# A change to a kernel

A Trainium2 kernel in Tile. Each change is traced through the code before it is run; then its result is given, and at the end why.

## The inputs

From the reference program:

~~~python
D_MODEL = 1024
BATCH = 1
SEQ = 1024
DEPTH = 1
N_NSA_HEADS = 8
NSA_KV_GROUPS = 2
NSA_HEAD_DIM = 64
CMP_LEN = 32
CMP_STRIDE = 16
CMP_HIDDEN = 256
SLC_BLOCK = 64
SLC_TOP_N = 16
WINDOW = 512
N_MLA_HEADS = 8
MLA_NOPE_DIM = 64
MLA_ROPE_DIM = 32
MLA_V_DIM = 64
MLA_Q_LORA = 256
MLA_KV_LORA = 128
ROPE_THETA = 10000.0
MIX_WIDTH = N_NSA_HEADS * NSA_HEAD_DIM + N_MLA_HEADS * MLA_V_DIM
D_FF = -(-8 * D_MODEL // (3 * 256)) * 256
D_PLE = 256
QBLK = 128
ALPHA = (2 * DEPTH) ** 0.25
BETA = (8 * DEPTH) ** -0.25
LN_EPS = 1e-5
RMS_EPS = 1e-6
NEG_INF = -1e30
FORCE_SCORE = 1e6
NSA_KV_W = NSA_KV_GROUPS * NSA_HEAD_DIM
IN_SPLITS = (N_NSA_HEADS * NSA_HEAD_DIM, NSA_KV_W, NSA_KV_W, NSA_KV_W, NSA_KV_W, NSA_KV_W, NSA_KV_W,
             3 * N_NSA_HEADS, MLA_Q_LORA, MLA_KV_LORA, MLA_ROPE_DIM)
D_IN = sum(IN_SPLITS)
kernel_name = 'hybrid_nsa_mla_deepnorm_block'
_first_inputs = setup_inputs
_narrow_inputs = setup_inputs
~~~

The reference program's inputs, by name, type and shape:

~~~text
x: float32 [1, 1024, 1024]
p: float32 [1, 1, 1024, 256]
w_in: float32 [1, 1024, 1720]
w_ck1: float32 [1, 2048, 256]
w_ck2: float32 [1, 256, 64]
pos_ck: float32 [1, 32, 64]
w_cv1: float32 [1, 2048, 256]
w_cv2: float32 [1, 256, 64]
pos_cv: float32 [1, 32, 64]
mla_q_norm: float32 [1, 256]
w_uq: float32 [1, 256, 768]
mla_kv_norm: float32 [1, 128]
w_ukv: float32 [1, 128, 1024]
w_out: float32 [1, 1024, 1024]
ln1_g: float32 [1, 1024]
ln1_b: float32 [1, 1024]
w_up: float32 [1, 1024, 5632]
w_down: float32 [1, 2816, 1024]
ln2_g: float32 [1, 1024]
ln2_b: float32 [1, 1024]
w_ple_gate: float32 [1, 1024, 1024]
w_ple: float32 [1, 256, 1024]
ln3_g: float32 [1, 1024]
ln3_b: float32 [1, 1024]
~~~

## The kernel

This version passes the check below. Parts that the changes do not touch are left out, as marked.

~~~python
import math
import numpy as np
import concourse.bass as bass
import concourse.tile as tile
from concourse import mybir
F32 = mybir.dt.float32
F32R = mybir.dt.float32r
AF = mybir.ActivationFunctionType
OP = mybir.AluOpType
PSUM = bass.MemoryType.PSUM
T = 1024
D = 1024
KT = D // 128
NB = T // 128
DH = 64
NCMP = 63
CSTEP = 16
HID = 256
WIN = 512
FF = 2816
NF = FF // 128
QL = 256
HM = 8
QKD = 96
ALPHA = 2.0 ** 0.25
LN_EPS = 1e-5
RMS_EPS = 1e-6
BIG = 1e33
LOWEST = 1e30
GELU_C = math.sqrt(2.0 / math.pi)
SLOTS = 43
HALVES = 8
PVLAG = 1
LAG = 1
SLOT = 64 + T
def f(ap):
    return ap.bitcast(F32)
def build(tc, A, out, dbg=None, stop=None):
    with tc.tile_pool(name="sb", bufs=1) as sb, tc.tile_pool(name="ps", bufs=1, space=PSUM) as ps_, tc.manual_schedule():
        body(tc, sb, ps_, A, out, dbg, stop)
def body(tc, sb, ps_, A, out, dbg, stop):
    nc = tc.nc
    pe, act, dve, pool = nc.tensor, nc.scalar, nc.vector, nc.gpsimd
    def dump(name, ap):
        if dbg is not None and name in dbg:
            nc.sync.dma_start(dbg[name], f(ap) if ap.dtype == F32R else ap)
    def slot(dt=F32, n=SLOT):
        return sb.tile([128, SLOT], dt, name="b", tag="b", bufs=SLOTS)[:, :n]
    def hslot(dt=F32, n=512):
        return sb.tile([128, 512], dt, name="h", tag="h", bufs=HALVES)[:, :n]
    def small(shape, tag, bufs, dt=F32):
        return sb.tile(shape, dt, name=tag, tag=tag, bufs=bufs)
    def bank():
        return ps_.tile([128, 512], F32, name="p", tag="p", bufs=8)
    def hi_lo(h, l, x, eng="act"):
        if eng == "act":
            act.activation(h, x, AF.Copy)
        else:
            pool.tensor_scalar(h, x, 1.0, 1.0, op0=OP.mult, op1=OP.mult)
        dve.tensor_sub(l, x, f(h))
    def mm3(ps, ah, al, bh, bl, start, stop):
        pe.matmul(ps, ah, bh, start=start, stop=False)
        pe.matmul(ps, ah, bl, start=False, stop=False)
        pe.matmul(ps, al, bh, start=False, stop=stop)
    def load_small(name, shape):
        t = sb.tile(shape, F32, name=name)
        nc.sync.dma_start(t, A[name])
        return t
    items = []
    for k in range(0, KT, 2):
        items += [(("x", k), A["xT"][k], T, "act"),
                  (("B", k), A["wB"][:, k:k + 2, :].rearrange("p k n -> p (k n)"), 768, "pool"),
                  (("x", k + 1), A["xT"][k + 1], T, "act")]
    for k in range(0, KT, 2):
        items.append((("A", k), A["wA"][:, k:k + 2, :].rearrange("p k n -> p (k n)"), 624, "pool"))
    def proj_item(ct):
        items.append((("T", ct), A["wT"][ct].rearrange("p k n -> p (k n)"), 1024, "pool"))
# ... lines 78 to 83 left out
    for nm in ("k", "v"):
        items.append(((nm, "2"), A[f"wc{nm}2"].rearrange("p k n -> p (k n)"), 256, "pool"))
    for ct in (5, 0, 1, 2, 3):
        proj_item(ct)
    for k in range(2):
        items.append((("uq", k), A["wuq"][:, k, :], 768, "pool"))
    items.append((("ukv", 0), A["wukv"], 1024, "pool"))
    for k in range(KT):
        items.append((("out", k), A["wout"][k], D, "pool"))
    for i in range(NF):
        items += [(("up", i, j), A["wup"][i, :, j, :], D, "pool") for j in range(2)]
        if i % 2 and i > 1:
            items[-1:-1] = [(("down", i - 3 + j), A["wdown"][i - 3 + j], D, "pool") for j in range(2)]
    items += [(("down", NF - 2 + j), A["wdown"][NF - 2 + j], D, "pool") for j in range(2)]
    for k in range(2):
        items.append((("p", k), A["pT"][k], T, "pool"))
        items.append((("ple", k), A["wple"][k], D, "pool"))
    for k in range(KT):
        items.append((("gate", k), A["wgate"][k], D, "pool"))
    where = {it[0]: i for i, it in enumerate(items)}
    assert len(where) == len(items)
    raw, parts = {}, {}
    at = {"dma": 0, "split": 0}
    def fetch(to):
        while at["dma"] < min(to, len(items)):
            key, src, n, eng = items[at["dma"]]
            raw[key] = slot(n=n)
            step = n if key[0] != "x" else 512
            for c in range(0, n, step):
                nc.sync.dma_start(raw[key][:, c:c + step], src[:, c:c + step])
            at["dma"] += 1
    def split(to):
        fetch(to)
        while at["split"] < min(to, len(items)):
            key, src, n, eng = items[at["split"]]
            r = raw.pop(key)
            h, l = slot(F32R, n), slot(F32R, n)
            step = n if key[0] != "x" else 512
            for c in range(0, n, step):
                hi_lo(h[:, c:c + step], l[:, c:c + step], r[:, c:c + step], eng)
            parts[key] = (h, l)
            at["split"] += 1
    def get(key, ahead=1, dma=3):
        i = where[key] + 1
        split(i + ahead)
        fetch(i + dma)
        return parts.pop(key)
    fetch(6)
    ident = sb.tile([128, 128], F32, name="ident")
    half = sb.tile([128, 1], F32, name="half")
    gate = sb.tile([128, NB, 24], F32, name="gate")
    kpe = sb.tile([128, NB, 32], F32, name="kpe")
    rstd = sb.tile([128, 2, NB, 2], F32, name="rstd")
    dve.memset(half, -0.5)
    X = {}
    def natural(tag, n, evac, first):
        banks = [bank() for _ in range(NB)]
        for kk in range(0, KT, 2):
            if first:
                X[kk] = get(("x", kk), 3, 9)
                X[kk + 1] = get(("x", kk + 1), 3, 9)
            wh, wl = get((tag, kk))
            for k in (kk, kk + 1):
                c = slice((k - kk) * n, (k - kk + 1) * n)
                for tb in range(NB):
                    ts = slice(tb * 128, tb * 128 + 128)
                    mm3(banks[tb][:, :n], X[k][0][:, ts], X[k][1][:, ts], wh[:, c], wl[:, c],
                        k == 0, k == KT - 1)
                    if k == KT - 1:
                        evac(tb, banks[tb])
    lat = [slot(n=768).rearrange("p (t n) -> p t n", t=2) for _ in range(NB // 2)]
    def evac_b(tb, ps):
        t = lat[tb // 2][:, tb % 2, :]
        if tb % 2:
            act.activation(t, ps[:, :384], AF.Copy)
        else:
            dve.tensor_copy(t, ps[:, :384])
    natural("B", 384, evac_b, True)
    nc.sync.dma_start(ident, A["ident"])
    cs = load_small("cs", [128, NB, 64])
    def rms():
        for tb in range(NB):
            sq = hslot(n=QL)
            t = lat[tb // 2][:, tb % 2, :]
            act.activation(sq, t[:, :QL], AF.Square, scale=1.0 / 16.0, accum_out=rstd[:, 0, tb, 0:1])
            act.activation(sq[:, :128], t[:, QL:], AF.Square, accum_out=rstd[:, 0, tb, 1:2])
        dve.tensor_scalar(rstd[:, 0, :, 0], rstd[:, 0, :, 0], 1.0, RMS_EPS, op0=OP.mult, op1=OP.add)
        dve.tensor_scalar(rstd[:, 0, :, 1], rstd[:, 0, :, 1], 1.0 / 128, RMS_EPS, op0=OP.mult, op1=OP.add)
        pool.tensor_tensor(rstd[:, 1, :, :], rstd[:, 0, :, :],
                           half.rearrange("p (a b) -> p a b", a=1).to_broadcast([128, NB, 2]), op=OP.pow)
    VV = [[slot(F32R, T).rearrange("p (t a d) -> p t a d", t=NB, a=2) for g in range(2)] for br in range(2)]
    def evac_a(tb, ps):
        for br in range(2):
            for g in range(2):
                v = ps[:, br * 128 + g * 64:br * 128 + g * 64 + 64]
                h, l = VV[br][g][:, tb, 0, :], VV[br][g][:, tb, 1, :]
                act.activation(h, v, AF.Copy)
                dve.tensor_sub(l, v, f(h))
        g = gate[:, tb, :]
        act.activation(g, ps[:, 288:312], AF.Exp, scale=-1.0)
        t = hslot(n=64).rearrange("p (a d) -> p a d", a=2)
        dve.tensor_mul(t[:, 0, :], ps[:, 256:288], cs[:, tb, :32])
        dve.tensor_mul(t[:, 1, :16], ps[:, 272:288], cs[:, tb, 32:48])
        dve.tensor_mul(t[:, 1, 16:], ps[:, 256:272], cs[:, tb, 48:])
        dve.tensor_add(kpe[:, tb, :], t[:, 0, :], t[:, 1, :])
        dve.tensor_scalar(g, g, 1.0, None, op0=OP.add)
        dve.reciprocal(g, g)
    natural("A", 312, evac_a, False)
    rms()
    QS = [None] * 8
    KS = [[None, None], [None, None]]
    KW = [[None, None], [None, None]]
    KC2 = [None, None]
    def evac_q(ct, hf, ps):
        ts = slice(hf * 512, hf * 512 + 512)
        for o in (0, 1):
            h = 2 * ct + o
            if hf == 0:
                QS[h] = slot(F32R, T)
            sc = -0.125 * 2.0 ** (h + 1)
            r = slice(64 * o, 64 * o + 64)
            r2 = slice(64 - 64 * o, 128 - 64 * o)
            act.activation(QS[h][r, ts], ps[r, :], AF.Copy, scale=sc)
            dve.scalar_tensor_tensor(QS[h][r2, ts], ps[r, :], sc, f(QS[h][r, ts]),
                                     op0=OP.mult, op1=OP.subtract)
    def evac_k(K, off):
        def go(ct, hf, ps):
            ts = slice(off + hf * 512, off + hf * 512 + 512)
            for g in (0, 1):
                if hf == 0:
                    K[g] = [slot(F32R, off + T), slot(F32R, off + T)]
                r = slice(64 * g, 64 * g + 64)
                r2 = slice(64 - 64 * g, 128 - 64 * g)
                h, l = K[g]
                act.activation(h[r, ts], ps[r, :], AF.Copy)
                dve.tensor_sub(l[r, ts], ps[r, :], f(h[r, ts]))
                act.activation(h[r2, ts], ps[r, :], AF.Copy)
                dve.tensor_sub(l[r2, ts], ps[r, :], f(h[r, ts]))
        return go
    def evac_c(i):
        def go(ct, hf, ps):
            if hf == 0:
                KC2[i] = slot(n=T).rearrange("p (g u) -> p g u", g=2)
            us = slice(hf * 256, hf * 256 + 256)
            for g in (0, 1):
                src = ps[64 * g:64 * g + 64, :].rearrange("p (u two) -> p two u", two=2)
                for par in (0, 1):
                    dst = KC2[i][64 * par:64 * par + 64, g, us]
                    if par:
                        dve.tensor_copy(dst, src[:, par, :])
                    else:
                        act.activation(dst, src[:, par, :], AF.Copy)
        return go
    def proj_t(ct, evac):
        wh, wl = get(("T", ct))
        for hf in range(2):
            ps = bank()
            ts = slice(hf * 512, hf * 512 + 512)
            for k in range(KT):
                c = slice(k * 128, k * 128 + 128)
                mm3(ps, wh[:, c], wl[:, c], X[k][0][:, ts], X[k][1][:, ts], k == 0, k == KT - 1)
            evac(ct, hf, ps)
    N2 = 2 * NCMP
    cpos = [load_small(n, [128, CSTEP]) for n in ("posk", "posv")]
    VC = sb.tile([64, 2, 2, DH], F32R, name="VC")
# ... lines 249 to 262 left out
    def comp_mm(i):
        ph = [bank(), bank()]
# ... lines 265 to 277 left out
        return ph
    def comp_act(ph):
        gl, hh, hl = slot(n=256), slot(F32R, 256), slot(F32R, 256)
        gl4 = gl.rearrange("p (m g c) -> p m g c", m=2, g=2)
# ... lines 282 to 300 left out
    hv = comp_act(phv)
    proj_t(4, evac_k(KS, 64))
    (hh, hl), (w2h, w2l) = hk, get(("k", "2"))
    pk = bank()
    for m in range(2):
        s = slice(m * 128, m * 128 + 128)
        mm3(pk[:, :128], w2h[:, s], w2l[:, s], hh[:, s], hl[:, s], m == 0, m == 1)
    for g in range(2):
        act.activation(KS[g][0][:, :64], pk[:, g * 64:g * 64 + 64], AF.Copy)
        dve.tensor_sub(KS[g][1][:, :64], pk[:, g * 64:g * 64 + 64], f(KS[g][0][:, :64]))
    (hh, hl), (w2h, w2l) = hv, get(("v", "2"))
    pv = bank()
    for g in range(2):
        for m in range(2):
            a = slice(m * 128 + g * 64, m * 128 + g * 64 + 64)
            b = slice(m * 128, m * 128 + 64)
            mm3(pv[:64, g * 64:g * 64 + 64], hh[:, a], hl[:, a], w2h[:, b], w2l[:, b], m == 0, m == 1)
    for g in range(2):
        act.activation(VC[:, g, 0, :], pv[:64, g * 64:g * 64 + 64], AF.Copy)
        dve.tensor_sub(VC[:, g, 1, :], pv[:64, g * 64:g * 64 + 64], f(VC[:, g, 0, :]))
    proj_t(5, evac_k(KW, 0))
    Ds = slot(n=T)
    nc.sync.dma_start(Ds, A["Ds"])
    Dw = load_small("Dw", [128, 128])
    Dc = load_small("Dc", [128, 120])
    for ct in range(4):
        proj_t(ct, evac_q)
    X.clear()
    MX = {}
    def mix_tile(part, tb):
        if (part, tb // 2) not in MX:
            MX[part, tb // 2] = slot(n=T).rearrange("p (t k q) -> p t k q", t=2, k=4)
        return MX[part, tb // 2][:, tb % 2]
    def scores(W, n, terms, segs, st):
        nch = -(-n // 512)
        step = (-(-n // nch) + 1) // 2 * 2
        seen = set()
        for c in range(nch):
            a0, a1 = c * step, min(n, (c + 1) * step)
            ps = bank()
            for i, (q, k) in enumerate(terms):
                pe.matmul(ps[:, :a1 - a0], q, k[:, a0:a1], start=i == 0, stop=i == len(terms) - 1)
            for (c0, c1, bias, scale, m) in segs:
                b0, b1 = max(a0, c0), min(a1, c1)
                if b0 >= b1:
                    continue
                init = st[:, m:m + 1] if m in seen else LOWEST
                seen.add(m)
                dve.tensor_tensor_reduce(out=W[:, b0:b1], in0=ps[:, b0 - a0:b1 - a0],
                                         in1=bias[:, b0 - c0:b1 - c0], op0=OP.add, op1=OP.min,
                                         scale=scale, scalar=init, accum_out=st[:, m:m + 1])
    class Unit:
        def __init__(self, n, segs, gates, guard, qk):
            self.n, self.segs, self.gates, self.guard, self._qk = n, segs, gates, guard, qk
        def qk(self):
            self.st = small([128, 6], "st", 24)
            self.W = slot(n=self.n)
            self._qk(self)
        def ex(self):
            k, st = len(self.segs), self.st
            for m, (c0, c1) in enumerate(self.segs):
                act.activation(self.W[:, c0:c1], self.W[:, c0:c1], AF.Exp, bias=st[:, m:m + 1], scale=-1.0,
                               accum_out=st[:, k + m:k + m + 1])
        def sm(self):
            k, st = len(self.segs), self.st
            if self.guard:
                dve.tensor_scalar(st[:, k:k + 1], st[:, k:k + 1], 1e-30, None, op0=OP.max)
            dve.reciprocal(st[:, 2 * k:3 * k], st[:, k:2 * k])
            for m, (c0, c1) in enumerate(self.segs):
                pool.tensor_scalar(self.W[:, c0:c1], self.W[:, c0:c1], st[:, 2 * k + m:2 * k + m + 1],
                                   self.gates[m], op0=OP.mult, op1=OP.mult)
    def nsa_unit(g, hh, qb, br):
        h = 4 * g + hh
        slope = 2.0 ** -(h + 1)
        k0 = max(0, qb - 4)
        n = 64 + 128 * (qb + 1) if br == 0 else 128 * (qb + 1 - k0)
        gt = gate[:, qb, 3 * h:3 * h + 3]
        def qk(u):
            q = QS[h][:, qb * 128:qb * 128 + 128]
            if br == 0:
                scores(u.W, n, [(q, KS[g][0]), (q, KS[g][1])],
                       [(0, 64, Dc[:, 56 - 8 * qb:120 - 8 * qb], slope, 0),
                        (64, n, Ds[:, T - 128 * (qb + 1):], slope, 1)], u.st)
            elif qb < 4:
                scores(u.W, n, [(q, KW[g][0]), (q, KW[g][1])],
                       [(0, n, Ds[:, T - n:], slope, 0)], u.st)
            else:
                scores(u.W, n, [(q, KW[g][0][:, k0 * 128:]), (q, KW[g][1][:, k0 * 128:])],
                       [(0, 128, Dw, slope, 0), (128, n, Ds[:, T - n + 128:], slope, 0)], u.st)
        if br == 0:
            return Unit(n, [(0, 64), (64, n)], [gt[:, 0:1], gt[:, 1:2]], qb == 0, qk)
        return Unit(n, [(0, n)], [gt[:, 2:3]], False, qk)
    class Group:
        def __init__(self, units, steps, first, fin):
            self.units, self.steps, self.first, self.fin = units, steps, first, fin
    state = {}
    held = []
    def tr(G, s):
        col, rows, u0, v = G.steps[s]
        pt = bank()
        th, tl = hslot(F32R), hslot(F32R)
        for i in range(u0, 4):
            pe.transpose(pt[:rows, i * 128:i * 128 + 128], G.units[i].W[:, col:col + rows], ident)
        c = slice(u0 * 128, 512)
        act.activation(th[:rows, c], pt[:rows, c], AF.Copy)
        dve.tensor_sub(tl[:rows, c], pt[:rows, c], f(th[:rows, c]))
        held.append((G, s, th, tl))
    def pvm():
        G, s, th, tl = held.pop(0)
# ... lines 410 to 423 left out
    def slices(G, nsl):
        n = len(G.steps)
        def sl(a, b):
            def go():
                for s in range(a, b):
                    tr(G, s)
                    while len(held) > PVLAG:
                        pvm()
            return go
        cut = [round(i * n / nsl) for i in range(nsl + 1)]
        return [sl(a, b) for a, b in zip(cut[:-1], cut[1:])]
    def fold(ps):
        t = hslot()[:64, :]
        act.activation(t, ps[64:128, :], AF.Copy)
        return t
    def nsa_fin(g, qb):
        def go(ps):
            t = fold(ps)
            pv4 = ps[:64, :].rearrange("p (a b q) -> p b a q", a=2, b=2)
            t4 = t.rearrange("p (a b q) -> p b a q", a=2, b=2)
            M = mix_tile(0, qb)
            for o in range(2):
                dve.tensor_add(M[64 * o:64 * o + 64, 2 * g:2 * g + 2, :], pv4[:, o], t4[:, o])
        return go
    def mla_fin(h, q0):
        def go(ps):
            t = fold(ps)
            r = slice(64 * (h % 2), 64 * (h % 2) + 64)
            for i in range(0, 4, 2):
                mix_tile(1, q0 + i)
                c = slice(i * 128, i * 128 + 256)
                dve.tensor_add(MX[1, (q0 + i) // 2][r, :, h // 2, :],
                               ps[:64, c].rearrange("p (t q) -> p t q", t=2),
                               t[:, c].rearrange("p (t q) -> p t q", t=2))
        return go
    M = {}
    SC = QKD ** -0.5
    def lat_weights():
        M["wuq"] = [get(("uq", k), 0, 2 - k) for k in range(2)]
        M["gq"] = load_small("gq", [128, 2])
        M["gkv"] = load_small("gkv", [128, 1])
        M["cT"] = (slot(F32R, T), slot(F32R, T))
    def lat_a(tb):
        def go():
            t = lat[tb // 2][:, tb % 2, :]
            pool.tensor_scalar(t[:, :QL], t[:, :QL], rstd[:, 1, tb, 0:1], 1.0, op0=OP.mult, op1=OP.mult)
            pool.tensor_scalar(t[:, QL:], t[:, QL:], rstd[:, 1, tb, 1:2], 1.0, op0=OP.mult, op1=OP.mult)
        return go
    def lat_b(tb):
        def go():
            t = lat[tb // 2][:, tb % 2, :]
            ts = slice(tb * 128, tb * 128 + 128)
            pt = bank()
            for k in range(3):
                pe.transpose(pt[:, k * 128:k * 128 + 128], t[:, k * 128:k * 128 + 128], ident)
            qh, ql = [hslot(F32R, 256).rearrange("p (k n) -> p k n", k=2) for _ in range(2)]
            ch, cl = M["cT"]
            for (h, l, p, g) in ((qh[:, 0, :], ql[:, 0, :], pt[:, :128], M["gq"][:, 0:1]),
                                 (qh[:, 1, :], ql[:, 1, :], pt[:, 128:256], M["gq"][:, 1:2]),
                                 (ch[:, ts], cl[:, ts], pt[:, 256:384], M["gkv"][:, 0:1])):
                act.activation(h, p, AF.Copy, scale=g)
                dve.scalar_tensor_tensor(l, p, g, f(h), op0=OP.mult, op1=OP.subtract)
            M["qc", tb] = qh, ql
        return go
    def lat_c(tb):
        def go():
            qh, ql = M.pop(("qc", tb))
            c4 = cs[:, tb, :].rearrange("p (o d) -> p o d", o=1)
            for i in range(2):
                if tb % 2 == 0:
                    M["qn", i, tb // 2] = slot(n=768).rearrange("p (t h d) -> p t h d", t=2, h=4)
                qn = M["qn", i, tb // 2][:, tb % 2]
                pq = bank()
                for k in range(2):
                    wh, wl = M["wuq"][k]
                    c = slice(i * 384, i * 384 + 384)
                    mm3(pq[:, :384], qh[:, k, :], ql[:, k, :], wh[:, c], wl[:, c], k == 0, k == 1)
                act.activation(qn.rearrange("p h d -> p (h d)"), pq[:, :384], AF.Copy, scale=-SC)
                t = hslot(n=256).rearrange("p (a h d) -> p a h d", a=2, h=4)
                dve.tensor_mul(t[:, 0, :, :], qn[:, :, 64:], c4[:, :, :32].to_broadcast([128, 4, 32]))
                dve.tensor_mul(t[:, 1, :, :16], qn[:, :, 80:], c4[:, :, 32:48].to_broadcast([128, 4, 16]))
                dve.tensor_mul(t[:, 1, :, 16:], qn[:, :, 64:80], c4[:, :, 48:].to_broadcast([128, 4, 16]))
                dve.tensor_add(qn[:, :, 64:], t[:, 0, :, :], t[:, 1, :, :])
            if tb == NB - 1:
                M.pop("wuq")
                lat.clear()
        return go
    def lat_pe():
        M["wkv"] = get(("ukv", 0), 0, 0)
        M["tri"] = slot(n=WIN + 128)
        nc.sync.dma_start(M["tri"], A["tri"])
        M["k"] = [(slot(F32R, T), slot(F32R, T)) for _ in range(2)]
        for hf in range(2):
            pt = bank()
            for i in range(4):
                pe.transpose(pt[:32, i * 128:i * 128 + 128], kpe[:, 4 * hf + i, :], ident)
            ts = slice(hf * 512, hf * 512 + 512)
            (h0, l0), (h1, l1) = M["k"]
            act.activation(h0[64:96, ts], pt[:32, :], AF.Copy)
            dve.tensor_sub(l0[64:96, ts], pt[:32, :], f(h0[64:96, ts]))
            act.activation(h1[64:96, ts], pt[:32, :], AF.Copy)
            dve.tensor_sub(l1[64:96, ts], pt[:32, :], f(h0[64:96, ts]))
    def lat_v(b, tb):
        def go():
            if tb % 2 == 0:
                M["v", b, tb // 2] = slot(F32R, T).rearrange("p (t h a d) -> p t h a d", t=2, h=4, a=2)
            V = M["v", b, tb // 2]
            ts = slice(tb * 128, tb * 128 + 128)
            c = slice(512 + b * 256, 768 + b * 256)
            (wh, wl), (ch, cl) = M["wkv"], M["cT"]
            p = bank()
            mm3(p[:, :256], ch[:, ts], cl[:, ts], wh[:, c], wl[:, c], True, True)
            p4 = p[:, :256].rearrange("p (h d) -> p h d", h=4)
            act.activation(V[:, tb % 2, :, 0, :], p4, AF.Copy)
            dve.tensor_sub(V[:, tb % 2, :, 1, :], p4, f(V[:, tb % 2, :, 0, :]))
        return go
    def lat_k(h):
        def go():
            (wh, wl), (ch, cl) = M["wkv"], M["cT"]
            c = slice(h * 64, h * 64 + 64)
            kh, kl = M["k"][h % 2]
            for hf in range(2):
                ts = slice(hf * 512, hf * 512 + 512)
                p = bank()
                mm3(p[:64, :], wh[:, c], wl[:, c], ch[:, ts], cl[:, ts], True, True)
                act.activation(kh[:64, ts], p[:64, :], AF.Copy)
                dve.tensor_sub(kl[:64, ts], p[:64, :], f(kh[:64, ts]))
        return go
    def lat_q(h):
        def go():
            M["q", h] = (slot(F32R, T), slot(F32R, T))
            qh, ql = M["q", h]
            for hf in range(2):
                p = bank()
                for i in range(4):
                    tb = 4 * hf + i
                    pe.transpose(p[:QKD, i * 128:i * 128 + 128],
                                 M["qn", h // 4, tb // 2][:, tb % 2, h % 4, :], ident)
                ts = slice(hf * 512, hf * 512 + 512)
                act.activation(qh[:QKD, ts], p[:QKD, :], AF.Copy)
                dve.tensor_sub(ql[:QKD, ts], p[:QKD, :], f(qh[:QKD, ts]))
        return go
    def mla_unit(h, qb):
        n = 128 * (qb + 1)
        def qk(u):
            (qh, ql), (kh, kl) = M["q", h], M["k"][h % 2]
            qs = slice(qb * 128, qb * 128 + 128)
            terms = [(qh[:QKD, qs], kh[:QKD, :]), (ql[:QKD, qs], kh[:QKD, :]), (qh[:QKD, qs], kl[:QKD, :])]
            tri = M["tri"]
            segs = []
            if n > 512:
                segs.append((0, n - 512, tri[:, :n - 512], 1.0, 0))
            w = min(n, 512)
            segs.append((n - w, n, tri[:, WIN + 128 - w:], 1.0, 0))
            scores(u.W, n, terms, segs, u.st)
        return Unit(n, [(0, n)], [1.0], False, qk)
    def pipeline(groups, hooks):
        pend = []
        t = 0
        prev = None
        for gi, G in enumerate(groups):
            for i, u in enumerate(G.units):
                u.qk()
                if prev is not None:
                    prev.sm()
                for hk in hooks.get((gi, i), []):
                    hk()
                while pend and pend[0][0] <= t:
                    pend.pop(0)[1]()
                u.ex()
                prev = u
                t += 1
            for k, s in enumerate(slices(G, 4)):
                pend.append((t + LAG + k, s))
        prev.sm()
        while pend:
            pend.pop(0)[1]()
        while held:
            pvm()
    groups = []
    for g in range(2):
        for qb in range(NB):
            for br in range(2):
                units = [nsa_unit(g, hh, qb, br) for hh in range(4)]
                def val(br, g, kb):
                    return lambda: VV[br][g][:, kb, :, :].rearrange("p a d -> p (a d)")
                if br == 0:
                    steps = [(64 + 128 * kb, 128, 0, val(0, g, kb)) for kb in range(qb + 1)]
                    steps.append((0, 64, 0, lambda g=g: VC[:, g, :, :].rearrange("p a d -> p (a d)")))
                    groups.append(Group(units, steps, True, None))
                else:
                    k0 = max(0, qb - 4)
                    steps = [(128 * (kb - k0), 128, 0, val(1, g, kb)) for kb in range(k0, qb + 1)]
                    groups.append(Group(units, steps, False, nsa_fin(g, qb)))
    hooks = {}
    def hook(gi, i, fn):
        hooks.setdefault((gi, i), []).append(fn)
    def lv(h, kb):
        return lambda: M["v", h // 4, kb // 2][:, kb % 2, h % 4, :, :].rearrange("p a d -> p (a d)")
    NG = len(groups)
    hook(16, 0, lat_weights)
    for tb in range(NB):
        hook(17 + tb, 0, lat_a(tb))
        hook(17 + tb, 2, lat_b(tb))
        hook(18 + tb, 0, lat_c(tb))
    hook(27, 0, lat_pe)
    hook(29, 0, lat_k(0))
    hook(30, 0, lat_q(0))
    for tb in range(NB):
        hook(NG + tb // 4, tb % 4, lat_v(0, tb))
        hook(NG + 6 + tb // 4, tb % 4, lat_v(1, tb))
    for h in range(HM):
        if h:
            hook(NG + 2 * h - 1, 0, lat_k(h))
            hook(NG + 2 * h - 1, 2, lat_q(h))
        for q0 in (0, 4):
            steps = [(kb * 128, 128, max(0, kb - q0), lv(h, kb)) for kb in range(q0 + 4)]
            groups.append(Group([mla_unit(h, q0 + i) for i in range(4)], steps, True, mla_fin(h, q0)))
    if stop == 1:
        groups = groups[:NG]
    pipeline(groups, hooks)
    M.clear()
    if stop == 1 or stop == 2:
        for part in range(stop):
            for tb in range(NB):
                dump(f"MX{part}{tb}", mix_tile(part, tb))
        return
    def layer_norm(x, gb):
        g, b = gb
        s = small([128, 16], "ls", 4)
        for i in range(2):
            dve.bn_stats(s[:, 6 * i:6 * i + 6], x[:, i * 512:i * 512 + 512])
        dve.bn_aggr(s[:, 12:14], s[:, :12])
        dve.tensor_scalar(s[:, 14:15], s[:, 13:14], LN_EPS, None, op0=OP.add)
        pool.tensor_tensor(s[:, 15:16], s[:, 14:15], half, op=OP.pow)
        dve.tensor_scalar(x, x, s[:, 12:13], s[:, 15:16], op0=OP.subtract, op1=OP.mult)
        dve.tensor_mul(x, x, g)
        dve.tensor_add(x, x, b)
    def load_ln(i):
        r = []
        for n in (f"ln{i}_g", f"ln{i}_b"):
            t = slot(n=D)
            a = A[n]
            nc.sync.dma_start(t, bass.AP(tensor=a.tensor, offset=a.offset, ap=[[0, 128], [1, D]]))
            r.append(t)
        return r
    ln = load_ln(1)
    WO = [get(("out", k), 0, 2) for k in range(KT)]
    acc = [None] * NB
    X1, XR, MH = {}, {}, {}
    def out_load(tb):
        XR[tb] = slot(n=D)
        nc.sync.dma_start(XR[tb], A["x"][tb * 128:tb * 128 + 128, :])
    def out_split(tb):
        mh, ml = slot(F32R, T), slot(F32R, T)
        for part in range(2):
            c = slice(part * 512, part * 512 + 512)
            hi_lo(mh[:, c], ml[:, c], mix_tile(part, tb).rearrange("p k q -> p (k q)"))
        MH[tb] = mh, ml
    def out_proj(tb):
        mh, ml = MH.pop(tb)
        xr = XR.pop(tb)
        acc[tb] = slot(n=D)
        for c in range(2):
            p = bank()
            cs_ = slice(c * 512, c * 512 + 512)
            for k in range(KT):
                ks = slice(k * 128, k * 128 + 128)
                mm3(p, mh[:, ks], ml[:, ks], WO[k][0][:, cs_], WO[k][1][:, cs_], k == 0, k == KT - 1)
            dve.scalar_tensor_tensor(acc[tb][:, cs_], xr[:, cs_], ALPHA, p, op0=OP.mult, op1=OP.add)
        layer_norm(acc[tb], ln)
    def tr_x1(tb):
# ... lines 696 to 699 left out
        for b in range(2):
            p = bank()
            for i in range(4):
                k = 4 * b + i
                pe.transpose(p[:, i * 128:i * 128 + 128], acc[tb][:, k * 128:k * 128 + 128], ident)
            for j in range(2):
                h, l = [a[:, :, q * 128:q * 128 + 128] for a in X1[hf, 2 * b + j]]
                src = p[:, j * 256:j * 256 + 256].rearrange("p (k t) -> p k t", k=2)
                act.activation(h, src, AF.Copy)
                dve.tensor_sub(l, src, f(h))
    out_load(0)
    out_load(1)
    out_split(0)
    for tb in range(NB):
        if tb + 2 < NB:
            out_load(tb + 2)
        if tb + 1 < NB:
            out_split(tb + 1)
        out_proj(tb)
        if 2 <= tb < 6:
            tr_x1(tb - 2)
    WO = None
    if stop == 3:
        for tb in range(NB):
            dump(f"X1{tb}", acc[tb])
        return
    H = {}
    def ffn_up(i, between=None):
        hh, hl = slot(F32R, T), slot(F32R, T)
        p = {}
        m = {}
        w = [None, None]
        order = [(0, 0), (0, 1), (1, 0), (1, 1)] if between is None else [(0, 0), (1, 0), (0, 1), (1, 1)]
        for n, (j, hf) in enumerate(order):
            if w[j] is None:
                w[j] = get(("up", i, j))
            p[j, hf] = bank()
            for k in range(KT):
                xh, xl = [a[:, k % 2, :] for a in X1[hf, k // 2]]
                c = slice(k * 128, k * 128 + 128)
                mm3(p[j, hf], w[j][0][:, c], w[j][1][:, c], xh, xl, k == 0, k == KT - 1)
            ts = slice(hf * 512, hf * 512 + 512)
            if j == 0:
                m[hf] = hslot()
                act.activation(m[hf], p[j, hf], AF.Silu)
            else:
                dve.tensor_mul(m[hf], m[hf], p[j, hf])
                hi_lo(hh[:, ts], hl[:, ts], m[hf], "act")
            if between is not None and n < 2:
                between(n)
        H[i] = (hh, hl)
    def ffn_down(fs, after):
        wd = {i: get(("down", i)) for i in fs}
        for tb in range(NB):
# ... lines 754 to 779 left out
    def after2(tb):
        layer_norm(acc[tb], ln2)
    def tr_x2(tb):
        h, l = slot(F32R, T), slot(F32R, T)
        for b in range(2):
            p = bank()
            for i in range(4):
                k = 4 * b + i
                pe.transpose(p[:, i * 128:i * 128 + 128], acc[tb][:, k * 128:k * 128 + 128], ident)
            c = slice(b * 512, b * 512 + 512)
            act.activation(h[:, c], p, AF.Copy)
            dve.tensor_sub(l[:, c], p, f(h[:, c]))
        X2[tb] = (h, l)
    def ple(tb):
        ts = slice(tb * 128, tb * 128 + 128)
        xh, xl = X2.pop(tb)
        for c in range(2):
            cs_ = slice(c * 512, c * 512 + 512)
            g = bank()
            for k in range(KT):
                ks = slice(k * 128, k * 128 + 128)
                mm3(g, xh[:, ks], xl[:, ks], WG[k][0][:, cs_], WG[k][1][:, cs_], k == 0, k == KT - 1)
            p = bank()
            for k in range(2):
                mm3(p, PT[k][0][:, ts], PT[k][1][:, ts], WP[k][0][:, cs_], WP[k][1][:, cs_], k == 0, k == 1)
            m = hslot()
            act.activation(m, g, AF.Sigmoid)
            dve.tensor_mul(m, m, p)
            dve.scalar_tensor_tensor(acc[tb][:, cs_], acc[tb][:, cs_], ALPHA, m, op0=OP.mult, op1=OP.add)
        layer_norm(acc[tb], ln3)
        nc.sync.dma_start(out[tb * 128:tb * 128 + 128, :], acc[tb])
    ffn_down([NF - 2, NF - 1], after2)
    PT, WP = [None] * 2, [None] * 2
# ... lines 813 to 815 left out
    WG = [get(("gate", k)) for k in range(KT)]
    tr_x2(0)
    tr_x2(1)
    for tb in range(NB):
        ple(tb)
        if tb + 2 < NB:
            tr_x2(tb + 2)
def consts():
    o = {"ident": np.eye(128, dtype=np.float32)}
    inv = (np.float32(10000.0) ** (-np.arange(16, dtype=np.float32) / np.float32(16))).astype(np.float32)
    ang = (np.arange(T, dtype=np.float32)[:, None] * inv[None, :]).astype(np.float64)
    co, si = np.cos(ang).astype(np.float32), np.sin(ang).astype(np.float32)
    cs = np.concatenate([co, co, -si, si], -1)
    o["cs"] = np.ascontiguousarray(cs.reshape(NB, 128, 64).transpose(1, 0, 2))
    i = np.arange(128)[:, None]
    d = i + 896 - np.arange(T)[None, :]
    o["Ds"] = np.where(d >= 0, d, BIG).astype(np.float32)
    d = i + WIN - np.arange(WIN + 128)[None, :]
    o["Dw"] = np.where(d < WIN, d, BIG).astype(np.float32)[:, :128]
    o["tri"] = np.where(d >= 0, 0.0, BIG).astype(np.float32)
    d = i + 896 - 31 - 16 * np.arange(120)[None, :]
    o["Dc"] = np.where(d >= 0, d, BIG).astype(np.float32)
    return o
def layouts(I):
    c = np.ascontiguousarray
    x, w = I["x"][0], I["w_in"][0]
    o = {}
    o["x"] = c(x)
    o["xT"] = c(x.T.reshape(KT, 128, T))
    wk = w.reshape(KT, 128, -1)
    off = [0, 512, 640, 768, 896, 1024, 1152, 1280, 1304, 1560, 1688, 1720]
    q, kc, vc, ks, vs, kw, vw, gl, cq, ckv, kpe = [wk[:, :, a:b] for a, b in zip(off[:-1], off[1:])]
    o["wT"] = c(np.stack([q[:, :, i * 128:i * 128 + 128] for i in range(4)] + [ks, kw, kc, vc]).transpose(0, 2, 1, 3))
    o["wA"] = c(np.concatenate([vs, vw, kpe, gl], -1).transpose(1, 0, 2))
    o["wB"] = c(np.concatenate([cq, ckv], -1).transpose(1, 0, 2))
    for n, m in (("posk", "pos_ck"), ("posv", "pos_cv")):
        o[n] = c(I[m][0].reshape(CSTEP, 128).T)
# ... lines 853 to 873 left out
def kernel(**inputs):
    import concourse.bacc as bacc
    from concourse.bass_utils import run_bass_kernel_spmd
    arrays = layouts({k: np.asarray(v) for k, v in inputs.items()})
    nc = bacc.Bacc("TRN2", target_bir_lowering=False, num_devices=1)
    A = {n: nc.dram_tensor("in_" + n, a.shape, mybir.dt.from_np(a.dtype), kind="ExternalInput").ap()
         for n, a in arrays.items()}
    out = nc.dram_tensor("out", (T, D), F32, kind="ExternalOutput").ap()
    with tile.TileContext(nc) as tc:
        build(tc, A, out)
    r = run_bass_kernel_spmd(nc, [{"in_" + n: a for n, a in arrays.items()}], core_ids=[0])
    return r.results[0]["out"].reshape(1, T, D)
~~~

## The check

Each version is built for the chip and then run in the instruction-level simulator with its race detector on. The run must end, and the outputs must be finite and agree with the reference within bounds. A version can fail by a data race, a semaphore race, a deadlock, NaN or inf, wrong values, a read of memory that it has not written, or a refusal by the build. The simulator fills memory that was never written with NaN and refuses most reads of bytes that still belong to an earlier tile. Tile gives a tile its slot at its first write; tiles of one tag take their slots in the order in which the code first writes them, while other ready work may be reordered; a deadlock over slots is found when the kernel is built. The race detector takes semaphore waits and drains, with what follows from them, as order. Queue order serves between TensorE's matmuls and transposes, except in the row-tile case below; on another engine it does not order a compute instruction's write after an earlier compute instruction's read, whatever the distance. It also counts as data races, when nothing orders them, two engines on one PSUM bank and 32-partition quadrant, reads included; two matmuls from different row tiles of one tiling mode into one bank and quadrant; and two Pool instructions in which different Q7 cores both read or both write the same 16 partitions, the cores being counted from each operand's start partition. A wait on an engine's compute instruction covers its earlier compute instructions. Most reads of SBUF or PSUM bytes last written under another tensor's name are refused, padding included.

## Change 1, to the kernel above

~~~diff
--- before.py
+++ after.py
@@ -30,15 +30,15 @@
 GELU_C = math.sqrt(2.0 / math.pi)
 SLOTS = 43
 HALVES = 8
-PVLAG = 1
-LAG = 1
+PVLAG = 2
+LAG = 2
 SLOT = 64 + T
 def f(ap):
     return ap.bitcast(F32)
 def build(tc, A, out, dbg=None, stop=None):
-    with tc.tile_pool(name="sb", bufs=1) as sb, tc.tile_pool(name="ps", bufs=1, space=PSUM) as ps_, tc.manual_schedule():
-        body(tc, sb, ps_, A, out, dbg, stop)
-def body(tc, sb, ps_, A, out, dbg, stop):
+    with tc.tile_pool(name="sb", bufs=1) as sb, tc.manual_schedule():
+        body(tc, sb, A, out, dbg, stop)
+def body(tc, sb, A, out, dbg, stop):
     nc = tc.nc
     pe, act, dve, pool = nc.tensor, nc.scalar, nc.vector, nc.gpsimd
     def dump(name, ap):
@@ -50,8 +50,17 @@
         return sb.tile([128, 512], dt, name="h", tag="h", bufs=HALVES)[:, :n]
     def small(shape, tag, bufs, dt=F32):
         return sb.tile(shape, dt, name=tag, tag=tag, bufs=bufs)
+    psum = {}
+    def banks_of(n):
+        if psum:
+            psum["pool"].release()
+            psum.clear()
+        if n:
+            psum["pool"] = tc.alloc_tile_pool(name="ps", bufs=1, space=PSUM, reuse_waits="tile")
+            psum["n"] = n
     def bank():
-        return ps_.tile([128, 512], F32, name="p", tag="p", bufs=8)
+        return psum["pool"].tile([128, 512], F32, name="p", tag="p", bufs=psum["n"])
+    banks_of(8)
     def hi_lo(h, l, x, eng="act"):
         if eng == "act":
             act.activation(h, x, AF.Copy)
@@ -171,25 +180,26 @@
         dve.tensor_scalar(rstd[:, 0, :, 1], rstd[:, 0, :, 1], 1.0 / 128, RMS_EPS, op0=OP.mult, op1=OP.add)
         pool.tensor_tensor(rstd[:, 1, :, :], rstd[:, 0, :, :],
                            half.rearrange("p (a b) -> p a b", a=1).to_broadcast([128, NB, 2]), op=OP.pow)
-    VV = [[slot(F32R, T).rearrange("p (t a d) -> p t a d", t=NB, a=2) for g in range(2)] for br in range(2)]
+    VV = [[slot(F32R, T).rearrange("p (t b a d) -> p t b a d", t=4, b=2, a=2) for _ in range(2)] for g in range(2)]
+    kg = hslot().rearrange("p (t n) -> p t n", t=NB)
     def evac_a(tb, ps):
-        for br in range(2):
-            for g in range(2):
-                v = ps[:, br * 128 + g * 64:br * 128 + g * 64 + 64]
-                h, l = VV[br][g][:, tb, 0, :], VV[br][g][:, tb, 1, :]
-                act.activation(h, v, AF.Copy)
-                dve.tensor_sub(l, v, f(h))
-        g = gate[:, tb, :]
-        act.activation(g, ps[:, 288:312], AF.Exp, scale=-1.0)
-        t = hslot(n=64).rearrange("p (a d) -> p a d", a=2)
-        dve.tensor_mul(t[:, 0, :], ps[:, 256:288], cs[:, tb, :32])
-        dve.tensor_mul(t[:, 1, :16], ps[:, 272:288], cs[:, tb, 32:48])
-        dve.tensor_mul(t[:, 1, 16:], ps[:, 256:272], cs[:, tb, 48:])
-        dve.tensor_add(kpe[:, tb, :], t[:, 0, :], t[:, 1, :])
-        dve.tensor_scalar(g, g, 1.0, None, op0=OP.add)
-        dve.reciprocal(g, g)
+        v = ps[:, :256].rearrange("p (b g d) -> p b g d", b=2, g=2)
+        V = [VV[g][tb // 4][:, tb % 4] for g in range(2)]
+        for g in range(2):
+            act.activation(V[g][:, :, 0, :], v[:, :, g, :], AF.Copy)
+        act.activation(kg[:, tb, :56], ps[:, 256:312], AF.Copy)
+        for g in range(2):
+            dve.tensor_sub(V[g][:, :, 1, :], v[:, :, g, :], f(V[g][:, :, 0, :]))
     natural("A", 312, evac_a, False)
-    rms()
+    def gates_rope():
+        act.activation(gate, kg[:, :, 32:56], AF.Exp, scale=-1.0)
+        t = hslot().rearrange("p (a t d) -> p a t d", a=2, t=NB)
+        dve.tensor_mul(t[:, 0, :, :], kg[:, :, :32], cs[:, :, :32])
+        dve.tensor_mul(t[:, 1, :, :16], kg[:, :, 16:32], cs[:, :, 32:48])
+        dve.tensor_mul(t[:, 1, :, 16:], kg[:, :, :16], cs[:, :, 48:])
+        dve.tensor_add(kpe, t[:, 0, :, :], t[:, 1, :, :])
+        dve.tensor_scalar(gate, gate, 1.0, None, op0=OP.add)
+        dve.reciprocal(gate, gate)
     QS = [None] * 8
     KS = [[None, None], [None, None]]
     KW = [[None, None], [None, None]]
@@ -319,36 +329,51 @@
         act.activation(VC[:, g, 0, :], pv[:64, g * 64:g * 64 + 64], AF.Copy)
         dve.tensor_sub(VC[:, g, 1, :], pv[:64, g * 64:g * 64 + 64], f(VC[:, g, 0, :]))
     proj_t(5, evac_k(KW, 0))
+    gates_rope()
+    rms()
     Ds = slot(n=T)
     nc.sync.dma_start(Ds, A["Ds"])
-    Dw = load_small("Dw", [128, 128])
+    Dw = slot(n=WIN + 128)
+    nc.sync.dma_start(Dw, A["Dw"])
     Dc = load_small("Dc", [128, 120])
     for ct in range(4):
         proj_t(ct, evac_q)
     X.clear()
+    banks_of(4)
     MX = {}
     def mix_tile(part, tb):
         if (part, tb // 2) not in MX:
             MX[part, tb // 2] = slot(n=T).rearrange("p (t k q) -> p t k q", t=2, k=4)
         return MX[part, tb // 2][:, tb % 2]
-    def scores(W, n, terms, segs, st):
-        nch = -(-n // 512)
-        step = (-(-n // nch) + 1) // 2 * 2
-        seen = set()
+    def fused(W, ps, bias, scale, m):
+        dve.tensor_tensor_reduce(out=W, in0=ps, in1=bias, op0=OP.add, op1=OP.min, scale=scale, scalar=LOWEST,
+                                 accum_out=m)
+    def qk_mm(ps, terms, c0, c1):
+        for i, (q, k) in enumerate(terms):
+            pe.matmul(ps, q, k[:, c0:c1], start=i == 0, stop=i == len(terms) - 1)
+    def scores(W, n, terms, head, bias, scale, st, hbias=None):
+        S = psum["pool"].tile([128, 2, 512], F32, name="s", tag="s", bufs=2)
+        nch = 1 if head + n <= 512 else 2
+        w = n // nch
+        if head + w > 512:
+            pc = bank()
+            qk_mm(pc[:, :head], terms, 0, head)
+            ph, off = pc[:, :head], 0
+        else:
+            ph, off = S[:, 0, :head], head
         for c in range(nch):
-            a0, a1 = c * step, min(n, (c + 1) * step)
-            ps = bank()
-            for i, (q, k) in enumerate(terms):
-                pe.matmul(ps[:, :a1 - a0], q, k[:, a0:a1], start=i == 0, stop=i == len(terms) - 1)
-            for (c0, c1, bias, scale, m) in segs:
-                b0, b1 = max(a0, c0), min(a1, c1)
-                if b0 >= b1:
-                    continue
-                init = st[:, m:m + 1] if m in seen else LOWEST
-                seen.add(m)
-                dve.tensor_tensor_reduce(out=W[:, b0:b1], in0=ps[:, b0 - a0:b1 - a0],
-                                         in1=bias[:, b0 - c0:b1 - c0], op0=OP.add, op1=OP.min,
-                                         scale=scale, scalar=init, accum_out=st[:, m:m + 1])
+            if c == 0 and off:
+                qk_mm(S[:, 0, :off + w], terms, 0, head + w)
+            else:
+                qk_mm(S[:, c, off:off + w], terms, head + c * w, head + c * w + w)
+        if head:
+            fused(W[:, :head], ph, hbias, scale, st[:, 0:1])
+        m = st[:, 1:2] if head else st[:, 0:1]
+        if nch == 1:
+            fused(W[:, head:head + n], S[:, 0, off:off + w], bias, scale, m)
+        else:
+            fused(W[:, head:head + n].rearrange("p (c w) -> p c w", c=2), S[:, :, off:off + w],
+                  bias.rearrange("p (c w) -> p c w", c=2), scale, m)
     class Unit:
         def __init__(self, n, segs, gates, guard, qk):
             self.n, self.segs, self.gates, self.guard, self._qk = n, segs, gates, guard, qk
@@ -378,15 +403,11 @@
         def qk(u):
             q = QS[h][:, qb * 128:qb * 128 + 128]
             if br == 0:
-                scores(u.W, n, [(q, KS[g][0]), (q, KS[g][1])],
-                       [(0, 64, Dc[:, 56 - 8 * qb:120 - 8 * qb], slope, 0),
-                        (64, n, Ds[:, T - 128 * (qb + 1):], slope, 1)], u.st)
-            elif qb < 4:
-                scores(u.W, n, [(q, KW[g][0]), (q, KW[g][1])],
-                       [(0, n, Ds[:, T - n:], slope, 0)], u.st)
+                scores(u.W, n - 64, [(q, KS[g][0]), (q, KS[g][1])], 64, Ds[:, T - 128 * (qb + 1):], slope, u.st,
+                       Dc[:, 56 - 8 * qb:120 - 8 * qb])
             else:
-                scores(u.W, n, [(q, KW[g][0][:, k0 * 128:]), (q, KW[g][1][:, k0 * 128:])],
-                       [(0, 128, Dw, slope, 0), (128, n, Ds[:, T - n + 128:], slope, 0)], u.st)
+                scores(u.W, n, [(q, KW[g][0][:, k0 * 128:]), (q, KW[g][1][:, k0 * 128:])], 0,
+                       Dw[:, WIN + 128 - n:], slope, u.st)
         if br == 0:
             return Unit(n, [(0, 64), (64, n)], [gt[:, 0:1], gt[:, 1:2]], qb == 0, qk)
         return Unit(n, [(0, n)], [gt[:, 2:3]], False, qk)
@@ -510,7 +531,7 @@
         return go
     def lat_pe():
         M["wkv"] = get(("ukv", 0), 0, 0)
-        M["tri"] = slot(n=WIN + 128)
+        M["tri"] = slot(n=T)
         nc.sync.dma_start(M["tri"], A["tri"])
         M["k"] = [(slot(F32R, T), slot(F32R, T)) for _ in range(2)]
         for hf in range(2):
@@ -569,13 +590,7 @@
             (qh, ql), (kh, kl) = M["q", h], M["k"][h % 2]
             qs = slice(qb * 128, qb * 128 + 128)
             terms = [(qh[:QKD, qs], kh[:QKD, :]), (ql[:QKD, qs], kh[:QKD, :]), (qh[:QKD, qs], kl[:QKD, :])]
-            tri = M["tri"]
-            segs = []
-            if n > 512:
-                segs.append((0, n - 512, tri[:, :n - 512], 1.0, 0))
-            w = min(n, 512)
-            segs.append((n - w, n, tri[:, WIN + 128 - w:], 1.0, 0))
-            scores(u.W, n, terms, segs, u.st)
+            scores(u.W, n, terms, 0, M["tri"][:, T - n:], 1.0, u.st)
         return Unit(n, [(0, n)], [1.0], False, qk)
     def pipeline(groups, hooks):
         pend = []
@@ -606,7 +621,7 @@
             for br in range(2):
                 units = [nsa_unit(g, hh, qb, br) for hh in range(4)]
                 def val(br, g, kb):
-                    return lambda: VV[br][g][:, kb, :, :].rearrange("p a d -> p (a d)")
+                    return lambda: VV[g][kb // 4][:, kb % 4, br, :, :].rearrange("p a d -> p (a d)")
                 if br == 0:
                     steps = [(64 + 128 * kb, 128, 0, val(0, g, kb)) for kb in range(qb + 1)]
                     steps.append((0, 64, 0, lambda g=g: VC[:, g, :, :].rearrange("p a d -> p (a d)")))
@@ -643,10 +658,12 @@
         groups = groups[:NG]
     pipeline(groups, hooks)
     M.clear()
+    banks_of(8)
     if stop == 1 or stop == 2:
         for part in range(stop):
             for tb in range(NB):
                 dump(f"MX{part}{tb}", mix_tile(part, tb))
+        banks_of(0)
         return
     def layer_norm(x, gb):
         g, b = gb
@@ -722,6 +739,7 @@
     if stop == 3:
         for tb in range(NB):
             dump(f"X1{tb}", acc[tb])
+        banks_of(0)
         return
     H = {}
     def ffn_up(i, between=None):
@@ -820,6 +838,7 @@
         ple(tb)
         if tb + 2 < NB:
             tr_x2(tb + 2)
+    banks_of(0)
 def consts():
     o = {"ident": np.eye(128, dtype=np.float32)}
     inv = (np.float32(10000.0) ** (-np.arange(16, dtype=np.float32) / np.float32(16))).astype(np.float32)
@@ -831,7 +850,8 @@
     d = i + 896 - np.arange(T)[None, :]
     o["Ds"] = np.where(d >= 0, d, BIG).astype(np.float32)
     d = i + WIN - np.arange(WIN + 128)[None, :]
-    o["Dw"] = np.where(d < WIN, d, BIG).astype(np.float32)[:, :128]
+    o["Dw"] = np.where((d >= 0) & (d < WIN), d, BIG).astype(np.float32)
+    d = i + 896 - np.arange(T)[None, :]
     o["tri"] = np.where(d >= 0, 0.0, BIG).astype(np.float32)
     d = i + 896 - 31 - 16 * np.arange(120)[None, :]
     o["Dc"] = np.where(d >= 0, d, BIG).astype(np.float32)
~~~

### Trace

**Step 1. Hunks.**
- `PVLAG`, `LAG` go from 1 to 2: life of tag "h" tiles in `held`, and of `W` tiles of tag "b".
- The PSUM pool becomes re-openable: `banks_of(8)`, `banks_of(4)` for attention plus tag "s", `banks_of(8)` again, `banks_of(0)` at each exit.
- `VV` is regrouped as `VV[g][tb // 4]`; the new `kg` is an "h" tile; `gates_rope()` batches gate and rope work after `proj_t(5, ...)`; `rms()` moves there too.
- `Dw` goes from its own [128, 128] tile to `slot(n=WIN + 128)`, tag "b".
- `scores` is rewritten with a two-bank tile `S` and one fused reduce; its callers and the `tri`/`Dw` constants follow.
- `SLOTS = 43` and `HALVES = 8` stay.

**Step 2. PSUM space and the bank bound.** In attention, tag "p" has 4 banks and tag "s" 2 × [128, 2, 512] F32, 2 × 4 KiB, so 4 banks: 8 in all, as the 16 KiB allow. Does any matmul cross a bank? With `head=64, n=128`: `nch=1`, `w=128`, columns 0:192. With `n=896`: `nch=2`, `w=448`, `head + w = 512`, which is not above 512; the first matmul takes `S[:, 0, :512]` and the second `S[:, 1, 64:512]`. With `n=1024`: `w=512`, `head + w = 576`, so the head goes to `pc` and each half fills one bank. With `head=0, n=640`: `w=320`. Every output stays inside one bank; closed.

**Step 3. Fused reduce.** Are two PSUM inputs read? `in0` is PSUM; `in1` is `Ds`, `Dw`, `Dc` or `tri`, all SBUF. For `n=640`, `Dw[:, 0:640]` has `d = i + 512 - j`, with both bounds now masked. For `n=128`, `Dw[:, 512:640]` has `d = i - j`. `tri[:, T - n:]` at `n=128` starts at 896, giving `d = i - j`. The masks agree with the old ones, and each segment is reduced once from `LOWEST`.

**Step 4. `evac_a`, `kg`, `gates_rope`.** `kg` is 8 × 64 columns; columns 0:56 are written per `tb`, and only 0:56 are read (0:32 and 32:56). `t` is 2 × 8 × 32 = 512, all written before the add. `gate` and `kpe` are written before attention, `rstd` before `lat_a` at group 17. `kg` holds one "h" tile through the compression phase, whose lines are partly left out; nothing is concluded there. For `VV`, writer index `tb // 4, tb % 4` and reader `kb // 4, kb % 4, br` agree.

**Step 5. Tag "h" under `PVLAG = 2`.** Before a `tr`, `held` has 2 pairs, 4 tiles; the new pair makes 6. `qh`, `ql` from `lat_b` live until `lat_c`, making 8 of 8. The fold tile comes after a pair has been popped. This fits exactly.

**Step 6. `W` tiles under `LAG = 2`.** A group that ends at count t has slices at t+2 to t+5. In an iteration the order is `u.qk()`, hooks, pending slices. The `W` of a group is read up to its last slice, so 10 `W` tiles can be live, against 9 before. Does tag "b", with 43, still hold? `Dw` also takes one more.

**Step 7. Early count, t=57 (group 14).** `lat` 4, `VV` 4, `QS` 8, `KS` 4, `KW` 4, `Ds` and `Dw` 2, `uq0` split plus two raw items 4, `MX` 3, `W` 48 to 57 is 10. The sum is 43, just enough.

**Step 8. `lat_pe`, group 27.** `VV[1]` 2, `QS` 4, `KS[1]` 2, `KW[1]` 2, `Ds` and `Dw` 2, `MX` 4, `cT` 2, `qn` 2 × 4 = 8, `ukv` 2, `tri` 1, `M["k"]` 4: 33. `lat` and `wuq` are finished. With 10 `W` at t=109 the sum is 43 again.

**Step 9. `hook(30, 0, lat_q(0))`, t=120.** Group 30 is g=1, qb=7, br=0. Its first `u.qk()` has written `W` 120. Group 28 (t=112 to 115) ended at 116, so its slices are due at 118, 119, 120 and 121. The hook comes before the slice of 120, so `W` 112 to 120, 9 tiles, are live. The base is still 33: `KS[1]` is read through t=123, `QS[4..7]`, `KW[1]` and `Dw` in group 31, `qn` by later `lat_q`, `MX` by `out_split`. That makes 42.

`M["q", h] = (slot(F32R, T), slot(F32R, T))` needs two more: 44 against 43. `qh` takes the last one; `ql`, first written by `dve.tensor_sub(ql[:QKD, ts], ...)`, has none. The old code gives 32 + 9 + 2 = 43 at this very point, which agrees with `SLOTS` and checks the count.

**Step 10. Can a later release feed `ql`?** The nearest release is group 28's `W`, after the slice at 121. Its transposes need "p" banks: `lat_q` holds two (hf 0 and hf 1, both read by the blocked `tensor_sub` sequence), the PV accumulator is expected to hold one (`pvm` is partly left out), and the first `tr` of slice 120 holds the fourth until `dve.tensor_sub(tl...)`, which stands behind `ql` on VectorE. The Trainium skill's overview of TensorE and VectorE queues gives VectorE as strict FIFO. The second `tr` then has no bank, and `pvm` needs `tl`. The context is `tc.manual_schedule()`, so the written order per engine is taken to stand; a reordering of VectorE work past `ql` is the only way out, and no printed line provides one. The cycle is: `ql` waits for `W` 112 to 115, their transposes wait for banks, the banks wait for VectorE behind `ql`.

**Step 11. Remaining places.** At the MLA groups, group 38: `MX` 8, `cT` 2, `qn` 4, `ukv` 2, `tri` 1, `k` 4, `q` 2, `v` 8, `W` up to 10: 41, fits. Pool re-opening with `reuse_waits="tile"` has tiles wait on earlier ones; no printed line shows an unordered access.

**Step 12. Weighing.** Values, masks, banks and "h" tiles hold up. The slot count at `lat_q(0)` is one over, from the `Dw` slot, while the longer lag keeps group 28's last transposes beyond that hook. This is independent of timing and is met when the kernel is built. The forecast is a deadlock over the slots of tag "b"; the residual doubt is how freely the manual order may be shifted.

Verdict before the run: it deadlocks (chance of passing: 13 in 100).

### Result

The version deadlocked.

~~~text
DeadlockException: Deadlock detected!
Tile b_4880 (needed by I-4887, InstTensorTensor from kernel.py::585) is waiting for a slot of tag 'b' (without tag= or offset=, a tile's tag is its name) of pool 'sb' (bufs=43); all of that tag's slots are held by b_1171, b_1172, b_1287, b_1288, b_1361, b_1363, b_1530, b_1533, b_1596, b_1599, b_1858, b_2177, b_2597, b_3095, b_3150, b_3151, b_3375, b_3389, b_3594, b_3608, b_3822, b_3836, b_4078, b_4092, b_412, b_413, b_4472, b_4473, b_4476, b_4478, b_4479, b_4480, b_4481, b_4617, b_4641, b_4677, b_4702, b_4727, b_4773, b_4795, b_4832, b_4866, b_4879.
Tile p_4906 (needed by I-4909, InstMatmult from kernel.py::424) is waiting for a slot of tag 'p' (without tag= or offset=, a tile's tag is its name) of pool 'ps' (bufs=4); all of that tag's slots are held by p_4850, p_4881, p_4888, p_4895.
If the tiles on a line above must be live at the same time, raise bufs= for their tag or give some of them another tag.
  line 902, in kernel: with tile.TileContext(nc) as tc:
~~~

## Trying a fix

Steps 9 and 10 found this: `b_4880` is `ql` of `lat_q(0)`, needed by I-4887, its `tensor_sub`. The 43 holders are the base of 33, `W` 112 to 120 (`b_4617` to `b_4866`) and `qh`, `b_4879`. The blocked bank is `p_4906`.

~~~diff
--- before.py
+++ after.py
@@ -644,5 +644,5 @@
     hook(27, 0, lat_pe)
     hook(29, 0, lat_k(0))
-    hook(30, 0, lat_q(0))
+    hook(31, 0, lat_q(0))
     for tb in range(NB):
         hook(NG + tb // 4, tb % 4, lat_v(0, tb))
~~~

At t=124 `KS[1]`, `QS[4]` and `Ds` have had their last reads, so the base is 29; with `W` 116 to 124 and the new pair, 40 of 43. Group 32 is the first reader. Without the pair, t=121 needs 33 + 10 = 43, exactly full. The MLA peaks recount to at most 41. Banks and "h" tiles are used as before. The remaining risk is a race or wrong value in the reopened PSUM pool or fused reduce, hidden so far. Chance of passing: 80 in 100.

The patched version passed the check.

The run confirms that `ql` gets its slot once `lat_q(0)` comes after the last use of `KS[1]`, and that the reopened PSUM pool and the fused reduce pass; it was not run on a chip. The patch cures the fault and keeps the change; `lat_q(0)` now comes four units before group 32, its first reader, where it came eight before. In the try, "The blocked bank is `p_4906`" is inexact: that is the tile waiting for a bank. Counts of 43 leave no spare slot.

## Why change 1 failed

The rule that decides comes from the message: a waiting tile needs a free slot of its tag, and here every release lies behind the wait. The VectorE subtractions queued behind the first write of `ql` would free the banks that group 28's last transposes need.

Before the change `Dw` had its own tile, outside tag "b", so the same hook needed 32 + 9 + 2 = 43 and fitted exactly.

On a chip. The build stops while the instructions are being ordered, so no program exists and nothing reaches a chip.

The trace in hindsight. The forecast was right. Step 9 decided it, with step 10 closing the way out.

Step 12 is false where it makes the lag a cause: "the longer lag keeps group 28's last transposes beyond that hook". With `LAG = 1` the last slice was due at 120, also after the hook, so nine `W` were live under either lag; `Dw` alone added the slot.

The result settles step 12's doubt about reordering: no VectorE work that would free a bank moved past `ql`. The pass of the patched version agrees with steps 7 and 8: their points fit in the 43 slots, though a pass alone does not show that they fill them. Step 10 took the accumulator's bank from the partly left-out `pvm`; the four held banks agree with it. Step 11 counts two `v` tiles too many: at group 38 the `lat_v(1, tb)` hooks have made at most two of their four, so `v` is at most 6 there and 41 is only an upper bound for that group.

To carry over. When a change adds a tile to a shared tag or lengthens the life of one, count the live tiles at each point that takes slots, hooks included. Where the count exceeds `bufs`, check whether the work that would release a slot can still run while the queue waits, with all that it needs, such as PSUM banks.
